# A change to a kernel

A Trainium2 kernel in raw Bass. Each change is traced through the code before it is run; then its result is given, and at the end why.

## The inputs

From the reference program:

~~~python
D_MODEL = 1024
BATCH = 1
SEQ = 256
DEPTH = 2
N_A_LAYERS = DEPTH // 2
N_B_LAYERS = DEPTH - N_A_LAYERS
DIFF_HEADS = 8
DIFF_SUB_DIM = D_MODEL // (2 * DIFF_HEADS)
DIFF_V_DIM = 2 * DIFF_SUB_DIM
SWA_Q_HEADS = 16
SWA_KV_HEADS = 2
SWA_HEAD_DIM = D_MODEL // SWA_Q_HEADS
SWA_GROUP = SWA_Q_HEADS // SWA_KV_HEADS
SWA_KV_WIDTH = SWA_KV_HEADS * SWA_HEAD_DIM
WINDOW = 128
BLOCK = 128
D_FF = 2816
ROPE_THETA = 500000.0
ROT_DIM = SWA_HEAD_DIM // 4
NORM_EPS = 1e-5
kernel_name = "yoco_diffattn_swa_sink_macaron"
_drawn_inputs = setup_inputs
def setup_inputs(seed: int = 0) -> dict:
    key = jax.random.key(seed)
    ks = iter(jax.random.split(key, 40))
    f32 = jnp.float32
    def dense(shape, fan_in):
        return jax.random.normal(next(ks), shape, f32) * (fan_in ** -0.5)
    def gain(shape):
        return 1.0 + 0.02 * jax.random.normal(next(ks), shape, f32)
    def small(shape, s):
        return s * jax.random.normal(next(ks), shape, f32)
    x = jax.random.normal(next(ks), (BATCH, SEQ, D_MODEL), f32)
    offsets = jax.random.randint(next(ks), (BATCH, 1), 0, 4096, dtype=jnp.int32)
    positions = jnp.arange(SEQ, dtype=jnp.int32)[None, :] + offsets
    return {
        "x": x,
        "positions": positions,
        "ln_ffn1": gain((DEPTH, D_MODEL)),
        "ffn1_w_gate": dense((DEPTH, D_MODEL, D_FF), D_MODEL),
        "ffn1_w_up": dense((DEPTH, D_MODEL, D_FF), D_MODEL),
        "ffn1_w_down": dense((DEPTH, D_FF, D_MODEL), D_FF),
        "ln_mix": gain((DEPTH, D_MODEL)),
        "ln_ffn2": gain((DEPTH, D_MODEL)),
        "ffn2_w_gate": dense((DEPTH, D_MODEL, D_FF), D_MODEL),
        "ffn2_w_up": dense((DEPTH, D_MODEL, D_FF), D_MODEL),
        "ffn2_w_down": dense((DEPTH, D_FF, D_MODEL), D_FF),
        "a_w_qkv": dense((N_A_LAYERS, D_MODEL, 3 * D_MODEL), D_MODEL),
        "a_w_o": dense((N_A_LAYERS, D_MODEL, D_MODEL), D_MODEL),
        "a_lambda_q1": small((N_A_LAYERS, DIFF_SUB_DIM), 0.1),
        "a_lambda_k1": small((N_A_LAYERS, DIFF_SUB_DIM), 0.1),
        "a_lambda_q2": small((N_A_LAYERS, DIFF_SUB_DIM), 0.1),
        "a_lambda_k2": small((N_A_LAYERS, DIFF_SUB_DIM), 0.1),
        "a_subln": gain((N_A_LAYERS, DIFF_V_DIM)),
        "b_w_q": dense((N_B_LAYERS, D_MODEL, D_MODEL), D_MODEL),
        "b_b_q": small((N_B_LAYERS, D_MODEL), 0.02),
        "b_sinks": small((N_B_LAYERS, SWA_Q_HEADS), 0.5),
        "b_w_o": dense((N_B_LAYERS, D_MODEL, D_MODEL), D_MODEL),
        "b_b_o": small((N_B_LAYERS, D_MODEL), 0.02),
        "kv_norm": gain((D_MODEL,)),
        "kv_w_k": dense((D_MODEL, SWA_KV_WIDTH), D_MODEL),
        "kv_b_k": small((SWA_KV_WIDTH,), 0.02),
        "kv_w_v": dense((D_MODEL, SWA_KV_WIDTH), D_MODEL),
        "kv_b_v": small((SWA_KV_WIDTH,), 0.02),
        "final_norm": gain((D_MODEL,)),
    }
def setup_inputs(seed=0):
    import zlib
    import numpy as np
    out = dict(_drawn_inputs(seed))
    spreads = {}
    factors = {'ln_ffn1': 4.238,
     'ln_ffn2': 6.343,
     'a_subln': 4.293,
     'b_b_q': 8.0,
     'b_sinks': 28.689,
     'b_b_o': 31.84,
     'kv_norm': 8.0,
     'kv_b_k': 59.708,
     'kv_b_v': 35.688,
     'final_norm': 7.506}
    for name, (base, spread) in spreads.items():
        noise = np.random.default_rng([zlib.crc32(name.encode()), seed]).standard_normal(out[name].shape)
        drawn = base * np.exp(spread * noise) if base else spread * noise
        out[name] = __import__('jax').numpy.asarray(drawn.astype(out[name].dtype))
    for name, factor in factors.items():
        out[name] = (out[name] * factor).astype(out[name].dtype)
    return out
~~~

## The kernel

This version passes the check below. Parts that the changes do not touch are left out, as marked.

~~~python
import math
from contextlib import ExitStack
import numpy as np
import concourse.bass as bass
from concourse import mybir
F32 = mybir.dt.float32
F32R = mybir.dt.float32r
BF16 = mybir.dt.bfloat16
I32 = mybir.dt.int32
ALU = mybir.AluOpType
ACT = mybir.ActivationFunctionType
AX = mybir.AxisListType
P = 128
# ... lines 14 to 18 left out
BANK = 512
UNIT = 2048
UNITS_HELD = 4
CH = 256
N_CHUNK = FF // CH
FT = FF // P
GU_UNITS = 2 * N_CHUNK
DN_UNITS = FT // 2
FFN_UNITS = GU_UNITS + DN_UNITS
# ... lines 28 to 38 left out
U_FFN1_0 = 0
U_QKV = U_FFN1_0 + FFN_UNITS
U_WO_A = U_QKV + 12
U_FFN2_0 = U_WO_A + 4
U_KV = U_FFN2_0 + FFN_UNITS
U_FFN1_1 = U_KV + 1
U_WQ = U_FFN1_1 + FFN_UNITS
U_WO_B = U_WQ + 4
U_FFN2_1 = U_WO_B + 4
N_UNITS = U_FFN2_1 + FFN_UNITS
DN_ORDER = [1, 3, 0, 5, 2, 4, 6, 7, 8, 9, 10]
SEVEN = [2, 4, 5, 6]
N_SEVEN = len(SEVEN)
SEVEN_END = SEVEN[-1] + 1
# ... lines 53 to 64 left out
        if self.turn is not None and key in self.per_turn:
# ... lines 66 to 68 left out
        self.turn, self.per_turn, self.before = turn, per_turn, dict(self.n)
# ... lines 70 to 83 left out
def trunk(nc, a, out):
    with ExitStack() as ctx:
        def sb(name, shape, dt=F32):
            return ctx.enter_context(nc.sbuf_tensor(name, shape, dt))
        def sem(name):
            return ctx.enter_context(nc.semaphore(name))
        raw = sb("raw", [P, UNITS_HELD, UNIT])
        w_hi = sb("w_hi", [P, UNITS_HELD, UNIT], F32R)
        w_lo = sb("w_lo", [P, UNITS_HELD, UNIT], F32R)
# ... lines 93 to 157 left out
        def h_sums_of(n, part, turn=None):
            if n == N_SEVEN - 1:
# ... lines 160 to 163 left out
        def h_sums_raw(n, turn=None):
            if n == N_SEVEN - 1:
# ... lines 166 to 202 left out
        s_raw = [sem(f"s_raw{i}") for i in range(UNITS_HELD)]
# ... lines 204 to 211 left out
        s_lo = sem("s_lo")
        s_used = sem("s_used")
        s_filled = sem("s_filled")
        s_read = [sem(f"s_read{b}") for b in range(8)]
        s_ident = sem("s_ident")
        s_mask = sem("s_mask")
        s_fold = sem("s_fold")
        s_trig = sem("s_trig")
        s_table = sem("s_table")
        s_lamd = sem("s_lamd")
        s_lame = sem("s_lame")
        s_res = sem("s_res")
        s_silu = sem("s_silu")
        s_turned = [sem(f"s_turned{i}") for i in range(NPOS)]
        s_bounced = [sem(f"s_bounced{i}") for i in range(NPOS)]
        s_hT = [sem(f"s_hT{i}") for i in range(NPOS)]
        s_hT_lo = [sem(f"s_hT_lo{i}") for i in range(NPOS)]
        s_last_turned = [sem(f"s_last_turned{i}") for i in range(NPOS)]
        s_last_bounced = [sem(f"s_last_bounced{i}") for i in range(NPOS)]
        s_last_hT = [sem(f"s_last_hT{i}") for i in range(NPOS)]
        s_last_lo = [sem(f"s_last_lo{i}") for i in range(NPOS)]
        s_gain_rows = sem("s_gain_rows")
        s_x_turned = [sem(f"s_x_turned{i}") for i in range(NPOS)]
        s_x_bounced = [[sem(f"s_x_bounced{i}{j}") for j in range(2)] for i in range(NPOS)]
        s_x_landed = [[sem(f"s_x_landed{i}{j}") for j in range(2)] for i in range(NPOS)]
        s_land_hi = [sem(f"s_land_hi{i}") for i in range(NPOS)]
        s_k_turned = sem("s_k_turned")
        s_k_bounced = [sem(f"s_k_bounced{j}") for j in range(2)]
        s_k_landed = [sem(f"s_k_landed{pos}") for pos in range(NPOS)]
        s_y = sem("s_y")
        s_y_hi = sem("s_y_hi")
        s_y_lo = [sem(f"s_y_lo{i}") for i in range(NPOS)]
        s_hipart = sem("s_hipart")
        s_o_hi = sem("s_o_hi")
        s_wo_half = sem("s_wo_half")
        s_last_rden = sem("s_last_rden")
        s_unit_half = sem("s_unit_half")
# ... lines 249 to 255 stand in the diff
        s_t_used = sem("s_t_used")
        s_ss = sem("s_ss")
        s_rstd = sem("s_rstd")
        s_xn = sem("s_xn")
        s_dve = sem("s_dve")
        s_pool = sem("s_pool")
        s_rope = sem("s_rope")
        s_negm = sem("s_negm")
        s_exp = sem("s_exp")
        s_mix = sem("s_mix")
        s_earg = sem("s_earg")
        s_esink = sem("s_esink")
        s_scaled = sem("s_scaled")
        s_oss = sem("s_oss")
        s_orstd = sem("s_orstd")
        s_on = sem("s_on")
        s_bo = sem("s_bo")
        s_kdup = sem("s_kdup")
        s_out = sem("s_out")
        s_part_ss = sem("s_part_ss")
        s_last_gained = sem("s_last_gained")
        s_last = sem("s_last")
        block = ctx.enter_context(nc.Block())
        def acc(pos, j):
            return 2 * pos + j
        def slot(u):
            return u % UNITS_HELD
        def own(pos):
            return slice(P * pos, P * (pos + 1))
        def per_bank(pos):
            return BANK // (P * (pos + 1))
        def rounds(pos):
            return HEADS // per_bank(pos)
        def pair(r):
            return (4, 5) if r % 2 == 0 else (6, 7)
        def round_no(pos, r):
            return r + pos * rounds(0)
# ... lines 293 to 338 left out
        def w_parts(u):
            if u == U_KV:
                return [f[:, KT:2 * KT, :].rearrange("p k s -> p (k s)") for f in (hT_hi, hT_lo)]
            return [f[:, slot(u), :] for f in (w_hi, w_lo)]
# ... lines 343 to 345 left out
        HALVED = [U_QKV + 2, U_QKV + 3, U_FFN2_1 + 2, U_FFN2_1 + 3]
# ... lines 347 to 360 left out
        def seven_no(f, n):
            return N_SEVEN * f + n + 1
        def raw_tile(u, k, j):
            return raw[:, slot(u), D * k + BANK * j:D * k + BANK * (j + 1)]
# ... lines 365 to 382 left out
        def first_full(i):
            return (s_part[0], s_part[1], s_raw[0], s_part[2], s_raw[1])[i]
        @block.tensor
        def _(pe):
# ... lines 387 to 400 left out
            def unit_ready(u, turn=None):
                pe.wait_ge(s_lo, u + 1 if turn is None else turn * UNITS_HELD + (u + 1))
            def columns_pass(u, half, pos, j, key, turn=None, part=None, name=None):
# ... lines 404 to 416 left out
                for k, i in terms:
# ... lines 418 to 424 left out
                    mm = nc.tensor.matmul(bank[b][:, :], xs[:, kt, own(pos)], ws[:, slot(u), cols],
# ... lines 426 to 434 left out
            def last_rows_pass(u, kt0, key):
                for j in range(2):
                    for k in range(2):
                        kt = kt0 + k
                        cols = slice(D * k + BANK * j, D * k + BANK * (j + 1))
                        for i, (lhs, ws) in enumerate(((hT_hi, w_hi), (hT_hi, w_lo), (hT_lo, w_hi))):
                            mm = nc.tensor.matmul(bank[acc(1, j)][:, :], lhs[:, kt, own(1)], ws[:, slot(u), cols],
# ... lines 442 to 446 left out
            def rows_pass(u, kt0, n_kt, pos, lhs_hi, lhs_lo, key, part=None, lo_ready=None, first=None):
# ... lines 448 to 456 left out
                for k in range(2) if part is None else (part,):
                    kt = kt0 + k
                    for j in range(2):
                        cols = slice(D * k + BANK * j, D * k + BANK * (j + 1))
                        for i, ws in enumerate((w_hi, w_lo)):
                            nc.tensor.matmul(bank[acc(pos, j)][:, :], lhs_hi[:, kt, own(pos)],
                                             ws[:, slot(u), cols], start=(first and kt == kt0 and i == 0),
# ... lines 464 to 466 left out
                    for j in range(2):
                        cols = slice(D * k + BANK * j, D * k + BANK * (j + 1))
                        mm = nc.tensor.matmul(bank[acc(pos, j)][:, :], lhs_lo[:, kt, own(pos)],
                                              w_hi[:, slot(u), cols], start=False, stop=(kt == n_kt - 1))
# ... lines 471 to 484 left out
            def seven(f, u, n):
                def a_tile(pos, k):
                    kt = 2 * DN_ORDER[SEVEN[n]] + k
# ... lines 488 to 490 left out
                def b_tile(k, j):
                    cols = slice(D * k + BANK * j, D * k + BANK * (j + 1))
                    return w_hi[:, slot(u), cols], w_lo[:, slot(u), cols]
# ... lines 494 to 496 left out
                begin, end = n == 0, n == N_SEVEN - 1
                pe.wait_ge(s_h_sums_lo, seven_no(f, n))
                pe.wait_ge(s_t_lo, seven_no(f, n))
# ... lines 500 to 511 left out
            def transposes(srcs, b, key, turn=None):
                take(b, turn)
                for i, src in enumerate(srcs):
# ... lines 515 to 531 left out
            def ffn(f, u0, name, next_name):
# ... lines 533 to 535 left out
                def first_tile(kt, pos):
# ... lines 537 to 546 left out
                    for i, (xs, ws) in enumerate(((xT_hi, w_hi), (xT_hi, w_lo), (xT_lo, w_hi))):
# ... lines 548 to 599 left out
                def down(ts, pos):
                    for i in ts:
# ... lines 602 to 605 left out
                        rows_pass(u0 + GU_UNITS + i, 2 * DN_ORDER[i], FT, pos, hT_hi, hT_lo, ("down", f),
# ... lines 607 to 611 left out
                for i in range(2, SEVEN_END):
                    if i in SEVEN:
                        seven(f, u0 + GU_UNITS + i, SEVEN.index(i))
# ... lines 615 to 632 left out
            def kv_pass(pos):
# ... lines 634 to 640 left out
                for kt in range(KT):
                    cols = slice(w * kt, w * (kt + 1))
                    for i, (xs, ws) in enumerate(((hT_hi, hi), (hT_hi, lo), (hT_lo, hi))):
# ... lines 644 to 649 left out
            def scores(layer, pos, r):
# ... lines 651 to 655 left out
                for i in range(n):
                    head = n * r + i
                    for c, b in enumerate(pair(r)):
# ... lines 659 to 669 left out
            def p_transposes(layer, pos, r):
# ... lines 671 to 676 left out
                for c, b in enumerate(pair(r)):
# ... lines 678 to 803 left out
            ffn(0, U_FFN1_0, "ln_ffn1_0", "ln_mix_0")
# ... lines 805 to 838 left out
            ffn(1, U_FFN2_0, "ln_ffn2_0", "kv_norm")
            kv_pass(0)
            ffn(2, U_FFN1_1, "ln_ffn1_1", "ln_mix_1")
# ... lines 842 to 867 left out
            ffn(3, U_FFN2_1, "ln_ffn2_1", None)
        @block.sync
        def _(sp):
            def load(u, parts, turn=None):
                if u >= UNITS_HELD:
                    n = u - UNITS_HELD + 1
                    sp.wait_ge(s_lo, n if turn is None else turn * UNITS_HELD + n)
                for i, (dst, src) in enumerate(parts):
                    sp.dma_start(dst, src).then_inc(s_raw[slot(u)], 16)
# ... lines 877 to 910 left out
            def ffn(f, u0, name, w_gate, w_up, w_down, l, *vectors):
                gate = w_gate[l].rearrange("(k p) f -> p k f", p=P)
                up = w_up[l].rearrange("(k p) f -> p k f", p=P)
                def unit(u, half, col, turn=None):
                    dst = raw[:, slot(u), :].rearrange("p (k g c) -> p k g c", k=4, g=2)
                    load(u, [(dst[:, :, i, :], w[:, 4 * half:4 * half + 4, bass.ds(col, CH)])
                             for i, w in enumerate((gate, up))], turn)
                for i, (kt0, kt1) in enumerate(FIRST_PARTS) if f == 0 else ():
                    dst = raw[:, kt0 // 4, BANK * (kt0 % 4):BANK * (kt0 % 4 + kt1 - kt0)].rearrange(
                        "p (k g c) -> p k g c", k=kt1 - kt0, g=2)
                    for g, w in enumerate((gate, up)):
# ... lines 922 to 934 left out
                def down(*ts):
                    view = w_down[l].rearrange("(k p) n -> p k n", p=P)
                    for i in ts:
                        u = u0 + GU_UNITS + i
                        dst = raw[:, slot(u), :].rearrange("p (k n) -> p k n", k=2)
                        if i - UNITS_HELD in SEVEN:
                            sp.wait_ge(s_t_sums, seven_no(f, SEVEN.index(i - UNITS_HELD)))
                        load(u, [(dst[:, k, :], view[:, 2 * DN_ORDER[i] + k, :]) for k in range(2)])
# ... lines 943 to 985 left out
            def rows(u0, n, w):
                view = w.rearrange("(k p) n -> p k n", p=P)
                for i in range(n):
                    dst = raw[:, slot(u0 + i), :].rearrange("p (k n) -> p k n", k=2)
# ... lines 990 to 1001 left out
            def columns(u0, n_chunks, w, name):
                view = w.rearrange("(k p) n -> p k n", p=P)
                for c in range(n_chunks):
                    for half in range(2):
                        u = u0 + 2 * c + half
                        dst = raw[:, slot(u), :].rearrange("p (k n) -> p k n", k=4)
# ... lines 1008 to 1013 left out
            def vector(name, u0):
                src = {"b_b_q": a["b_b_q"][0:1], "b_b_o": a["b_b_o"][0:1], "final_norm": a["final_norm"].unsqueeze(0)}[name]
                n = VECS.index(name)
                sp.wait_ge(s_used, u0 + GU_UNITS + SEVEN[n] + 1)
                sp.dma_start(vec[:, n, :], src.to_broadcast([P, D])).then_inc(s_vec[n], 16)
            def load_x(pos, j):
                cols = slice(BANK * j, BANK * (j + 1))
                sp.dma_start(x[:, pos, cols], a["x"][0, own(pos), cols]).then_inc(s_x[2 * pos + j], 16)
            load_x(0, 0)
            ffn(0, U_FFN1_0, "ln_ffn1_0", a["ffn1_w_gate"], a["ffn1_w_up"], a["ffn1_w_down"], 0)
            columns(U_QKV, 6, a["a_w_qkv"][0], "ln_mix_0")
            k_exchanged(0)
            rows(U_WO_A, 4, a["a_w_o"][0])
            k_exchanged(1)
            ffn(1, U_FFN2_0, "ln_ffn2_0", a["ffn2_w_gate"], a["ffn2_w_up"], a["ffn2_w_down"], 0)
            dst = raw[:, slot(U_KV), :].rearrange("p (k g c) -> p k g c", k=KT, g=2)
            load(U_KV, [(dst[:, :, i, :], a[w].rearrange("(k p) n -> p k n", p=P))
                        for i, w in enumerate(("kv_w_k", "kv_w_v"))])
            ffn(2, U_FFN1_1, "kv_norm", a["ffn1_w_gate"], a["ffn1_w_up"], a["ffn1_w_down"], 1, "b_b_q", "b_b_o")
            columns(U_WQ, 2, a["b_w_q"][0], "ln_mix_1")
            rows(U_WO_B, 4, a["b_w_o"][0])
            ffn(3, U_FFN2_1, "ln_ffn2_1", a["ffn2_w_gate"], a["ffn2_w_up"], a["ffn2_w_down"], 1, "final_norm")
            sp.wait_ge(s_xn, 1)
            sp.dma_start(out[0, own(0), :], xn[:, 0, :]).then_inc(s_out, 16)
            sp.wait_ge(s_xn, 2)
            sp.dma_start(out[0, own(1), BANK:D], xn[:, 1, BANK:D]).then_inc(s_out, 16)
            sp.wait_ge(s_out, 16 * 3)
        @block.gpsimd
        def _(pool):
            t = Tally()
            def link(ins):
                ins.then_inc(s_pool, 1)
                pool.wait_ge(s_pool, t.next("pool"))
            link(nc.gpsimd.memset(ident[:, :], 0.0))
            nc.gpsimd.affine_select(out=ident[:, :], in_=ident[:, :], compare_op=ALU.not_equal, fill=1.0,
                                    base=0, pattern=[[-1, P]], channel_multiplier=1).then_inc(s_ident, 1)
            nc.gpsimd.memset(mhalf[:, :], -0.5).then_inc(s_ident, 1)
            pool.wait_ge(s_ident, 2)
            def norm_scale(pos):
                pool.wait_ge(s_ss, t.next("ss"))
                link(nc.gpsimd.tensor_scalar(ms[:, pos:pos + 1], ss[:, pos:pos + 1], 1.0 / D, EPS,
# ... lines 1055 to 1060 stand in the diff
                link(nc.gpsimd.memset(m, 0.0))
            for m in (mask_a, mask_b):
                nc.gpsimd.affine_select(out=m[:, 1, :], in_=m[:, 1, :], compare_op=ALU.is_ge, fill=MASKED,
                                        base=0, pattern=[[-1, P]], channel_multiplier=1).then_inc(s_mask, 1)
            nc.gpsimd.affine_select(out=mask_b[:, 0, :], in_=mask_b[:, 0, :], compare_op=ALU.is_gt, fill=MASKED,
                                    base=0, pattern=[[1, P]], channel_multiplier=-1).then_inc(s_mask, 1)
            for i in range(ROT // 2):
# ... lines 1068 to 1073 stand in the diff
            for i, name in enumerate(("a_lambda_q1", "a_lambda_k1", "a_lambda_q2", "a_lambda_k2")):
                pool.dma_start(lams[:, i, :], a[name][0:1].to_broadcast([P, HD])).then_inc(s_small, 16)
            pool.dma_start(gsub[:, :], a["a_subln"][0:1].to_broadcast([P, KVW])).then_inc(s_small, 16)
            pool.dma_start(sinks[:, :], a["b_sinks"][0:1].to_broadcast([P, 2 * HEADS])).then_inc(s_small, 16)
            for i, name in enumerate(("kv_b_k", "kv_b_v")):
                pool.dma_start(bkv[:, KVW * i:KVW * (i + 1)],
                               a[name].unsqueeze(0).to_broadcast([P, KVW])).then_inc(s_small, 16)
            for i, name in enumerate(RAW):
                src = {"ln_mix_0": a["ln_mix"][0], "ln_ffn2_0": a["ln_ffn2"][0], "kv_norm": a["kv_norm"],
                       "ln_ffn1_1": a["ln_ffn1"][1], "ln_mix_1": a["ln_mix"][1], "ln_ffn2_1": a["ln_ffn2"][1]}[name]
                pool.dma_start(gain_rows[KT * i:KT * (i + 1), :],
                               src.rearrange("(k p) -> k p", p=P)).then_inc(s_gain_rows, 16)
            pool.wait_ge(s_pos, 32)
            link(nc.gpsimd.tensor_copy(pos_f[:, :], pos_i[:, :]))
            for pos in range(NPOS):
                link(nc.gpsimd.tensor_scalar(ang[:, pos, :], inv_freq[:, :], pos_f[:, pos:pos + 1], None, ALU.mult))
            NEAREST = 1.5 * 2.0 ** 23
            for unit in (4096.0, 1.0):
                link(nc.gpsimd.tensor_scalar(turns[:, :, :], ang[:, :, :], 1.0 / (2 * math.pi * unit), NEAREST,
                                             ALU.mult, ALU.add))
                link(nc.gpsimd.tensor_scalar(turns[:, :, :], turns[:, :, :], -NEAREST, None, ALU.add))
                for part in split_2pi():
                    link(nc.gpsimd.tensor_scalar(whole[:, :, :], turns[:, :, :], part * unit, None, ALU.mult))
                    link(nc.gpsimd.tensor_tensor(ang[:, :, :], ang[:, :, :], whole[:, :, :], ALU.subtract))
            PI = 3.1415925
            nc.gpsimd.tensor_scalar(ang[:, :, :], ang[:, :, :], PI, -PI, ALU.min, ALU.max).then_inc(s_fold, 1)
            pool.wait_ge(s_small, 16 * 8)
            pairs = lams.rearrange("p (i e) d -> p i e d", e=2)
            link(nc.gpsimd.tensor_tensor(lamp, pairs[:, :, 0, :], pairs[:, :, 1, :], ALU.mult))
            w = HD // 2
            while w:
                dst = lamd[:, :].unsqueeze(2) if w == 1 else lamp[:, :, 0:w]
                ins = nc.gpsimd.tensor_tensor(dst, lamp[:, :, 0:w], lamp[:, :, w:2 * w], ALU.add)
                if w > 1:
                    link(ins)
                w //= 2
            ins.then_inc(s_lamd, 1)
# ... lines 1111 to 1114 left out
            link(nc.gpsimd.tensor_scalar(cos2[:, :, 0, :], turns[:, :, :], -2.0, 1.0, ALU.mult, ALU.add))
# ... lines 1116 to 1118 left out
            link(nc.gpsimd.tensor_tensor(neglam[:, :], lame[:, 1:2], lame[:, 0:1], ALU.subtract))
            nc.gpsimd.tensor_scalar(neglam[:, :], neglam[:, :], -LAMBDA_INIT, None, ALU.add).then_inc(s_table, 1)
            def rope(view, n, pos):
                half = ROT // 2
                c = cos2[:, pos, :, :].rearrange("p a b -> p (a b)").unsqueeze(1).to_broadcast([P, n, ROT])
                straight, crossed = rot[:, 0, 0:n, :], rot[:, 1, 0:n, :]
                if t.last("rope"):
                    pool.wait_ge(s_rope, t.last("rope"))
                nc.gpsimd.tensor_tensor(straight, view[:, :, 0:ROT], c, ALU.mult).then_inc(s_pool, 1)
                t.next("pool")
                for i in range(2):
                    nc.gpsimd.tensor_tensor(crossed[:, :, half * i:half * (i + 1)],
                                            view[:, :, half * (1 - i):half * (2 - i)],
                                            sin2[:, pos, i:i + 1, :].to_broadcast([P, n, half]),
                                            ALU.mult).then_inc(s_pool, 1)
                    t.next("pool")
                pool.wait_ge(s_pool, t.last("pool"))
                return nc.gpsimd.tensor_tensor(view[:, :, 0:ROT], straight, crossed, ALU.add)
            norm_scale(0)
            norm_scale(1)
            pool.wait_ge(s_table, TABLES)
            for which, view in enumerate((q_a, k_a)):
                for pos in range(NPOS):
                    for j in range(2):
                        in_sbuf(pool, ("qkv", which, j, pos))
                        cols = slice(BANK * j, BANK * (j + 1))
                        rope(view[:, pos, cols].rearrange("p (g d) -> p g d", d=HD), HEADS, pos).then_inc(s_rope, 1)
                        t.next("rope")
            def sub_norm_scale(pos, j):
                heads = slice(4 * j, 4 * j + 4)
                pool.wait_ge(s_oss, half_no(pos, j))
                link(nc.gpsimd.tensor_scalar(oms[:, pos, heads], oss[:, pos, heads], 1.0 / (2 * HD), EPS,
                                             ALU.mult, ALU.add))
                nc.gpsimd.tensor_tensor(orstd[:, pos, heads], oms[:, pos, heads], mhalf[:, 0:4],
                                        ALU.pow).then_inc(s_orstd, 1)
            for pos in range(NPOS):
                for j in range(2):
# ... lines 1156 to 1161 stand in the diff
                in_sbuf(pool, ("kv", pos))
                keys = kvb[:, pos, 0:KVW].rearrange("p (g d) -> p g d", d=HD)
                link(rope(keys, 2, pos))
# ... lines 1165 to 1170 stand in the diff
                for j in range(2):
                    in_sbuf(pool, ("q_b", j, pos))
                    cols = slice(BANK * j, BANK * (j + 1))
                    rope(xn[:, pos, cols].rearrange("p (g d) -> p g d", d=HD), HEADS, pos).then_inc(s_rope, 1)
# ... lines 1175 to 1180 stand in the diff
        @block.scalar
        def _(act):
            act.dma_start(first_rows, a["ln_ffn1"][0, :].rearrange("(k p) -> k p", p=P)).then_inc(s_first_rows, 16)
            first_up = a["ffn1_w_up"][0].rearrange("(k p) f -> p k f", p=P)
            for kt in range(2):
                act.dma_start(tile_of(raw, kt)[:, CH:2 * CH], first_up[:, kt, 0:CH]).then_inc(first_full(kt), 16)
            def split(u, turn=None):
                if u >= N_UNITS:
                    return
                grow = 0 if turn is None else turn
                act.wait_ge(s_raw[slot(u)], grow * 32 + 32 * (u // UNITS_HELD + 1))
                if u >= UNITS_HELD:
                    n = u - UNITS_HELD + 1
# ... lines 1194 to 1200 stand in the diff
                nc.scalar.activation(t_of(t_split, n, 0), t_of(t_raw, n, 1), ACT.Copy).then_inc(s_t_hi, 1)
            def h_sums_high(f, n, turn=None):
                if (f, n) == (2, N_SEVEN - 1):
                    act.wait_ge(s_kdup, 2)
                act.wait_ge(s_h_sums, seven_no(f, n) if turn is None else turn + seven_no(f, 0))
                nc.scalar.activation(h_sums_of(n, 0, turn), h_sums_raw(n, turn), ACT.Copy).then_inc(s_h_sums_hi, 1)
            t = Tally()
            def junk_free():
                for key, done in (("ss", s_ss), ("oss", s_oss)):
                    if t.last(key):
                        act.wait_ge(done, t.last(key))
            def square(pos, key=None):
                if key is None:
                    for j in range(2):
                        act.wait_ge(s_x[2 * pos + j], 16)
                else:
                    in_sbuf(act, (*key, pos, 1))
                junk_free()
                t.next("ss")
                nc.scalar.activation(junk[:, :], x[:, pos, :], ACT.Square,
                                     accum_out=ss[:, pos:pos + 1]).then_inc(s_ss, 1)
            def x_hi(name, key=None):
                for j in range(2):
                    if name == "kv_norm":
                        act.wait_ge(s_y, j + 1)
                    else:
                        in_sbuf(act, ("xT", *key, j))
                    nc.scalar.activation(x_parts(name)[0][:, 4 * j:4 * j + 4, own(0)],
                                         y_of(name, j).rearrange("p (t s) -> p t s", t=4),
                                         ACT.Copy).then_inc(s_y_hi, 1)
            def landed_hi(name, pos, j):
                act.wait_ge(s_x_landed[pos][j], 16 * H_READS * (move_no(name, pos) + 1))
                for kt in range(4 * j, 4 * j + 4):
                    nc.scalar.activation(squares(x_parts(name)[0], pos, kt), landed_tile(pos, kt), ACT.Copy,
                                         scale=gain_column(name, kt)).then_inc(s_land_hi[pos], 1)
            def ffn(f, u0, name, aside=None):
                def silu_gate(pos, j, g, turn=None):
# ... lines 1238 to 1240 left out
                    else:
                        n = u0 + 4 * g + 2 * j + 2
                        act.wait_ge(s_used, n if turn is None else turn * UNITS_HELD + n)
# ... lines 1244 to 1303 left out
                h_sums_high(f, N_SEVEN - 1)
# ... lines 1305 to 1316 left out
                act.wait_ge(s_used, u0 + GU_UNITS + SEVEN_END)
# ... lines 1318 to 1401 left out
            ffn(0, U_FFN1_0, "ln_ffn1_0", tables)
# ... lines 1403 to 1494 left out
            next_phase(0, U_FFN2_0, "ln_ffn2_0")
            ffn(1, U_FFN2_0, "ln_ffn2_0")
# ... lines 1497 to 1499 left out
            split(U_FFN1_1)
            x_hi("ln_ffn1_1", ("down", 1))
            split(U_FFN1_1 + 1)
            split(U_FFN1_1 + 2)
            square(1, ("down", 1))
            split(U_FFN1_1 + 3)
            ffn(2, U_FFN1_1, "ln_ffn1_1")
# ... lines 1507 to 1522 left out
            split(U_WO_B + 2)
            transposed(qT[:, 4:8, own(1)], acc(1, 0), ("qT_b", 1, 1))
            o_hi(1, 0, 1)
            exps(1, 1, 1, (0,))
            p_transposed(1, 1, 0)
            exps(1, 1, 1, (1,))
            split(U_WO_B + 3)
            p_transposed(1, 1, 1)
            exps(1, 1, 2)
            o_hi(1, 1, 0)
            exps(1, 1, 3)
            scaled(1, 3)
            p_transposed(1, 1, 2)
            p_transposed(1, 1, 3)
            next_phase(1, U_FFN2_1, "ln_ffn2_1")
            ffn(3, U_FFN2_1, "ln_ffn2_1")
            square(0, ("down", 3))
            act.wait_ge(s_ss, t.last("ss"))
            for j in range(2):
                cols = slice(BANK * j, BANK * (j + 1))
                act.wait_ge(s_res, j + 1)
                nc.scalar.activation(junk[:, cols], x[:, 1, cols], ACT.Square, scale=1.0 / 32.0,
                                     accum_out=ss_part[:, j:j + 1]).then_inc(s_part_ss, 1)
            act.wait_ge(s_last_gained, 1)
            act.wait_ge(s_rstd, rstd_count("final_norm", 1))
            nc.scalar.activation(xn[:, 1, 0:BANK], xn[:, 1, 0:BANK], ACT.Copy, scale=rstd[:, 1:2]).then_inc(s_last, 1)
            act.wait_ge(s_last, 1)
            act.dma_start(out[0, own(1), 0:BANK], xn[:, 1, 0:BANK]).then_inc(s_out, 16)
        @block.vector
        def _(dve):
            t = Tally()
            def link(ins):
                ins.then_inc(s_dve, 1)
                dve.wait_ge(s_dve, t.next("dve"))
            def split(u, turn=None):
                if u >= N_UNITS:
                    return
# ... lines 1560 to 1569 stand in the diff
                elif n == 1:
                    for pos in range(NPOS):
                        dve.wait_ge(s_bounced[pos], block_no(f, H_BLOCKS - 1) * 16)
# ... lines 1573 to 1579 stand in the diff
                nc.vector.tensor_tensor(t3, t2, raw_tile(u, 0, 0), ALU.subtract).then_inc(s_t_sums, 1)
            def t_low(f, n):
                dve.wait_ge(s_t_hi, seven_no(f, n))
                nc.vector.tensor_tensor(t_of(t_split, n, 1), t_of(t_raw, n, 1), t_of(t_split, n, 0).bitcast(F32),
                                        ALU.subtract).then_inc(s_t_lo, 1)
            def h_sum(f, n, turn=None):
                def a_tile(pos, k):
                    return a_copy[pos][:, P * k:P * (k + 1)]
                def s_raw_tile(i):
                    return h_sums_raw(n, turn)[:, P * (i - 1):P * i]
                dve.wait_ge(s_dve, t.last("dve"))
                link(nc.vector.tensor_tensor(s_raw_tile(1), a_tile(1, 0), a_tile(1, 1), ALU.subtract))
                link(nc.vector.tensor_tensor(s_raw_tile(2), a_tile(0, 0), s_raw_tile(1), ALU.subtract))
                nc.vector.tensor_tensor(s_raw_tile(3), a_tile(1, 0), a_tile(0, 0), ALU.subtract)
                nc.vector.tensor_tensor(s_raw_tile(4), a_tile(0, 1), s_raw_tile(2),
                                        ALU.subtract).then_inc(s_h_sums, 1)
            def a_copied(pos):
                nc.vector.tensor_copy(a_copy[pos].rearrange("p (t q s) -> p t q s", t=2, q=4),
                                      landed[pos].rearrange("p (q t s) -> p t q s", q=4, t=4)[:, 0:2, :, :]
                                      ).then_inc(s_dve, 1)
                t.next("dve")
            def h_sum_low(f, n, turn=None):
                dve.wait_ge(s_h_sums_hi, seven_no(f, n) if turn is None else turn + seven_no(f, 0))
                nc.vector.tensor_tensor(h_sums_of(n, 1, turn), h_sums_raw(n, turn), h_sums_of(n, 0, turn).bitcast(F32),
                                        ALU.subtract).then_inc(s_h_sums_lo, 1)
            def seven_added(f):
                def counted(ins):
                    ins.then_inc(s_dve, 1)
                    t.next("dve")
                def into_x(pos, j, src, scale):
                    cols = slice(BANK * j, BANK * (j + 1))
                    return nc.vector.scalar_tensor_tensor(out=x[:, pos, cols], in0=src, scalar=scale,
                                                          in1=x[:, pos, cols], op0=ALU.mult, op1=ALU.add)
                in_sbuf(dve, ("seven", f, 4))
                nc.vector.tensor_tensor(p6_less, bank[5][:, :], p1_copy, ALU.subtract).then_inc(s_read[5], 1)
                counted(into_x(0, 0, p1_copy, 0.5))
                in_sbuf(dve, ("seven", f, 5))
                nc.vector.tensor_tensor(p5_more, bank[7][:, :], p6_less, ALU.add).then_inc(s_read[7], 1)
# ... lines 1618 to 1627 left out
            def split_half(u, part, first=s_wo_half):
# ... lines 1629 to 1631 left out
                nc.vector.tensor_tensor(lo[:, cols], raw[:, slot(u), cols], hi[:, cols].bitcast(F32),
                                        ALU.subtract).then_inc((first, s_lo)[part], 1)
            def x_gained(name, key, last=True):
                for j, b in enumerate(x_banks(0)):
# ... lines 1636 to 1656 left out
            def residual_turned(key, pos, scale, u_last, u_between=None):
# ... lines 1658 to 1661 left out
                for j in range(2):
                    cols = slice(BANK * j, BANK * (j + 1))
                    nc.vector.scalar_tensor_tensor(out=x[:, pos, cols], in0=bank[acc(pos, j)][:, :], scalar=scale,
                                                   in1=x[:, pos, cols], op0=ALU.mult,
                                                   op1=ALU.add).then_inc(s_read[acc(pos, j)], 1)
# ... lines 1667 to 1674 left out
            def residual(key, pos, scale, u_last):
# ... lines 1676 to 1679 left out
                for j in range(2):
                    cols = slice(BANK * j, BANK * (j + 1))
                    nc.vector.scalar_tensor_tensor(out=x[:, pos, cols], in0=bank[acc(pos, j)][:, :], scalar=scale,
                                                   in1=x[:, pos, cols], op0=ALU.mult,
                                                   op1=ALU.add).then_inc(s_read[acc(pos, j)], 1)
# ... lines 1685 to 1699 left out
            def add_bias(dst, pos, b, w, bias):
                nc.vector.scalar_tensor_tensor(out=dst, in0=bank[b][:, 0:w], scalar=rstd[:, pos:pos + 1], in1=bias,
                                               op0=ALU.mult, op1=ALU.add).then_inc(s_read[b], 1)
            def ffn(f, u0, name):
# ... lines 1704 to 1734 left out
                def turn_of(g, turn=None):
# ... lines 1736 to 1753 left out
                    split(u0 + 4 * g + 6, turn)
                    split(u0 + 4 * g + 7, turn)
                    mul(1, 1)
                    h_turned(1, g, 0 if turn is None else turn)
                    h_lo(0, g, 0 if turn is None else turn)
                    mul(0, 0)
                    if turn is not None:
                        h_sum(f, 0, turn)
                        dve.wait_ge(s_h_sums, turn + seven_no(f, 0))
                    if g < 4:
                        a_copied(0)
                    if turn is not None:
                        h_sum_low(f, 0, turn)
                def first_turn():
                    dve.wait_ge(s_rstd, rstd_count(name, 0))
                    mul(0, 0)
                    dve.wait_ge(s_rstd, rstd_count(name, 1))
                    mul(1, 0)
                    split(4)
                    split(5)
                    split(6)
                    mul(0, 1)
                    h_turned(0, 0)
                    mul(1, 1)
                    split(7)
                    h_turned(1, 0)
                    h_lo(0, 0)
                    mul(0, 0)
                    a_copied(0)
                if f == 0:
                    first_turn()
                else:
                    dve.wait_ge(s_rstd, rstd_count(name, 0))
                    mul(0, 0)
                    turn_of(0)
                with dve.Fori(0, LOOP_TURNS) as turn:
                    t.enter(turn, {"silu": 4, "hipart": 2, "dve": 4})
# ... lines 1791 to 1797 stand in the diff
                split(u0 + 24)
# ... lines 1799 to 1816 stand in the diff
                t_low(f, 3)
                split(u0 + 29)
                h_last_lo(0)
                h_last_lo(1)
                for i in range(30, 33):
                    split(u0 + i)
                seven_added(f)
            def maxima(layer, pos, r, cs=(0, 1)):
                n, keys = per_bank(pos), P * (pos + 1)
                mask = (mask_a, mask_b)[layer][:, 1 - pos:2, :].rearrange("p b k -> p (b k)")
                if (layer, pos, r) == (0, 0, 0):
                    dve.wait_ge(s_mask, 3)
                p = probs[r % 2].rearrange("p (i c k) -> p i c k", i=n, c=2)
                if layer == 1 and r >= 2:
                    dve.wait_ge(s_filled, filled["pT", layer, pos, r - 2, 1])
                elif layer == 1 and pos == 1:
                    dve.wait_ge(s_filled, filled["pT", layer, 0, r, 1])
                for c in cs:
                    b = pair(r)[c]
                    dve.wait_ge(s_filled, filled["scores", layer, pos, r, c])
                    for i in range(n):
                        head = n * r + i
                        least = -MASKED if layer == 0 else negsink[:, 2 * head + c:2 * head + c + 1]
                        ins = nc.vector.tensor_tensor_reduce(p[:, i, c, :], bank[b][:, keys * i:keys * (i + 1)], mask,
                                                             -SCALE, least, ALU.add, ALU.min, negm[:, pos, head, c:c + 1])
                        ins.then_inc(s_negm if i < n - 1 else s_read[b], 1)
            def k_turn(pos, j):
                dve.wait_ge(s_rope, rotated("k_a", pos, j))
                nc.vector.transpose(k_turned[pos][j].rearrange("p (q t s) -> p t q s", q=4, t=4),
                                    k_a[:, pos, BANK * j:BANK * (j + 1)].rearrange("p (t q s) -> p t q s", t=4, q=4)
                                    ).then_inc(s_k_turned, 1)
            def combine(pos, r):
                n, keys = per_bank(pos), P * (pos + 1)
                heads = slice(n * r, n * (r + 1))
                dve.wait_ge(s_exp, exp_count(0, pos, r, 1))
                link(nc.vector.reciprocal(rden[:, pos, heads, :], den[:, pos, heads, :]))
                link(nc.vector.scalar_tensor_tensor(out=coef[:, pos, heads], in0=den[:, pos, heads, 0],
# ... lines 1854 to 1856 left out
                for i in range(n):
                    head = n * r + i
                    ins = nc.vector.scalar_tensor_tensor(out=a_mix[:, r % 2, keys * i:keys * (i + 1)],
                                                         in0=p[:, i, 1, :], scalar=coef[:, pos, head:head + 1],
                                                         in1=p[:, i, 0, :], op0=ALU.mult, op1=ALU.add)
                ins.then_inc(s_mix, 1)
            def reciprocals(pos, r):
# ... lines 1864 to 1866 left out
                link(nc.vector.tensor_tensor(den[:, pos, heads, :], den[:, pos, heads, :],
                                             sink_e[:, pos, heads, :], ALU.add))
# ... lines 1869 to 1976 left out
            ffn(0, U_FFN1_0, "ln_ffn1_0")
# ... lines 1978 to 2013 left out
            next_phase(0, U_FFN2_0, "ln_ffn2_0")
            ffn(1, U_FFN2_0, "ln_ffn2_0")
# ... lines 2016 to 2020 left out
            split(U_FFN1_1)
            x_lo("ln_ffn1_1")
            residual_turned(("down", 1), 1, 0.5, U_KV - 1, U_FFN1_1 + 1)
# ... lines 2024 to 2026 left out
            split(U_FFN1_1 + 2)
            split(U_FFN1_1 + 3)
            ffn(2, U_FFN1_1, "ln_ffn1_1")
# ... lines 2030 to 2040 left out
            def sink_minus_max(pos, r):
                in_sbuf(dve, ("scores", 1, pos, r, 1))
                heads = slice(per_bank(pos) * r, per_bank(pos) * (r + 1))
                nc.vector.tensor_tensor(sink_e[:, pos, heads, :], negm[:, pos, heads, :],
                                        sinks[:, :].rearrange("p (h c) -> p h c", c=2)[:, heads, :],
                                        ALU.add).then_inc(s_earg, 1)
            def biased(pos):
# ... lines 2048 to 2050 left out
                nc.vector.tensor_tensor(x[:, pos, :], x[:, pos, :], vec[:, vo, :], ALU.add).then_inc(s_bo, 1)
# ... lines 2052 to 2084 left out
            next_phase(1, U_FFN2_1, "ln_ffn2_1")
            ffn(3, U_FFN2_1, "ln_ffn2_1")
# ... lines 2087 to 2092 left out
            for j in range(2):
# ... lines 2094 to 2098 left out
                nc.vector.scalar_tensor_tensor(out=x[:, 1, cols], in0=bank[acc(1, j)][:, :], scalar=0.5,
                                               in1=x[:, 1, cols], op0=ALU.mult, op1=ALU.add).then_inc(s_res, 1)
# ... lines 2101 to 2105 left out
            nc.vector.tensor_scalar(ms[:, 1:2], ss_part[:, 0:1], ss_part[:, 1:2], EPS, ALU.add,
                                    ALU.add).then_inc(s_part_ss, 1)
# ... lines 2108 to 2110 left out
_INS = ["x", "positions", "ln_ffn1", "ffn1_w_gate", "ffn1_w_up", "ffn1_w_down", "ln_mix", "ln_ffn2",
        "ffn2_w_gate", "ffn2_w_up", "ffn2_w_down", "a_w_qkv", "a_w_o", "a_lambda_q1", "a_lambda_k1",
# ... lines 2113 to 2127 left out
~~~

## The check

Each version is built for the chip and then run in the instruction-level simulator with its race detector on. The run must end, and the outputs must be finite and agree with the reference within bounds. A version can fail by a data race, a semaphore race, a deadlock, NaN or inf, wrong values, a read of memory that it has not written, or a refusal by the build. The simulator fills memory that was never written with NaN and refuses most reads of bytes that still belong to an earlier tile.

## Change 1, to the kernel above

~~~diff
--- before.py
+++ after.py
@@ -249,7 +249,7 @@
         s_h_sums = sem("s_h_sums")
         s_h_sums_hi = sem("s_h_sums_hi")
         s_h_sums_lo = sem("s_h_sums_lo")
-        s_t1 = sem("s_t1")
+        s_t1 = [sem(f"s_t1_{n}") for n in range(N_SEVEN)]
         s_t_sums = sem("s_t_sums")
         s_t_hi = sem("s_t_hi")
         s_t_lo = sem("s_t_lo")
@@ -1055,6 +1055,13 @@
                                              ALU.mult, ALU.add))
                 nc.gpsimd.tensor_tensor(rstd[:, pos:pos + 1], ms[:, pos:pos + 1], mhalf[:, 0:1],
                                         ALU.pow).then_inc(s_rstd, 1)
+            def first_sums(f, u0, w_down):
+                for n, i in enumerate(SEVEN):
+                    u = u0 + GU_UNITS + i
+                    pool.wait_ge(s_raw[slot(u)], 32 * (u // UNITS_HELD + 1))
+                    row = 2 * P * DN_ORDER[i]
+                    pool.dma_start(raw_tile(u, 0, 1), w_down[row:row + P, 0:BANK],
+                                   accum_op=ALU.add).then_inc(s_t1[n], 16)
             norm_scale(0)
             norm_scale(1)
             for m in (mask_a[:, :, :], mask_b[:, :, :]):
@@ -1068,6 +1075,7 @@
                 freq = float(np.float32(THETA ** (-2.0 * i / ROT)))
                 nc.gpsimd.memset(inv_freq[:, i:i + 1], freq).then_inc(s_pool, 1)
                 t.next("pool")
+            first_sums(0, U_FFN1_0, a["ffn1_w_down"][0])
             pool.wait_ge(s_last_hT[1], 16 * H_READS)
             for pos in range(NPOS):
                 pool.dma_start(pos_i[:, pos:pos + 1], a["positions"][0, own(pos)].unsqueeze(1)).then_inc(s_pos, 16)
@@ -1156,6 +1164,7 @@
                     sub_norm_scale(pos, j)
             norm_scale(0)
             norm_scale(1)
+            first_sums(1, U_FFN2_0, a["ffn2_w_down"][0])
             norm_scale(0)
             norm_scale(1)
             for pos in range(NPOS):
@@ -1165,6 +1174,7 @@
                 for e in range(2):
                     ins = nc.gpsimd.tensor_copy(kdup[:, pos, :, e, :], keys)
                 ins.then_inc(s_kdup, 1)
+            first_sums(2, U_FFN1_1, a["ffn1_w_down"][1])
             norm_scale(0)
             norm_scale(1)
             for pos in range(NPOS):
@@ -1175,6 +1185,7 @@
                     t.next("rope")
             norm_scale(0)
             norm_scale(1)
+            first_sums(3, U_FFN2_1, a["ffn2_w_down"][1])
             norm_scale(0)
             pool.wait_ge(s_part_ss, 3)
             nc.gpsimd.tensor_tensor(rstd[:, 1:2], ms[:, 1:2], mhalf[:, 0:1], ALU.pow).then_inc(s_rstd, 1)
@@ -1194,7 +1205,7 @@
                     act.wait_ge(s_used, n if turn is None else turn * UNITS_HELD + n)
                 nc.scalar.activation(w_parts(u)[0], raw[:, slot(u), :], ACT.Copy).then_inc(s_hi, 1)
             def split_with_t1(u, f, n):
-                act.wait_ge(s_t1, seven_no(f, n))
+                act.wait_ge(s_t1[n], 16 * (f + 1))
                 split(u)
             def t_high(f, n):
                 act.wait_ge(s_t_sums, seven_no(f, n))
@@ -1560,10 +1571,6 @@
                 dve.wait_ge(s_hi, u + 1 if turn is None else turn * UNITS_HELD + (u + 1))
                 hi, lo = w_parts(u)
                 nc.vector.tensor_tensor(lo, raw[:, slot(u), :], hi.bitcast(F32), ALU.subtract).then_inc(s_lo, 1)
-            def t_first(f, u, n):
-                dve.wait_ge(s_raw[slot(u)], 32 * (u // UNITS_HELD + 1))
-                nc.vector.tensor_tensor(raw_tile(u, 0, 1), raw_tile(u, 0, 1), raw_tile(u, 0, 0),
-                                        ALU.add).then_inc(s_t1, 1)
             def t_sums(f, u, n):
                 if n == 0:
                     dve.wait_ge(s_used, u - SEVEN[0])
@@ -1573,7 +1580,7 @@
                         dve.wait_ge(s_last_bounced[pos], (f + 1) * 16)
                 else:
                     dve.wait_ge(s_t_used, seven_no(f, n - 2))
-                dve.wait_ge(s_t1, seven_no(f, n))
+                dve.wait_ge(s_t1[n], 16 * (f + 1))
                 t2, t4, t3 = [t_of(t_raw, n, 1)[:, BANK * i:BANK * (i + 1)] for i in range(3)]
                 link(nc.vector.tensor_tensor(t2, raw_tile(u, 0, 1), raw_tile(u, 1, 1), ALU.add))
                 nc.vector.tensor_tensor(t4, t2, raw_tile(u, 1, 0), ALU.add)
@@ -1791,7 +1798,6 @@
                     turn_of(1, turn)
                 t.leave(LOOP_TURNS)
                 turn_of(4)
-                t_first(f, u0 + 24, 0)
                 h_last_turned(0)
                 dve.wait_ge(s_turned[1], block_no(f, H_BLOCKS - 1))
                 h_sum(f, N_SEVEN - 1)
@@ -1799,18 +1805,15 @@
                 mul(1, 0, 5)
                 h_last_turned(1)
                 t_sums(f, u0 + 24, 0)
-                t_first(f, u0 + 26, 1)
                 split(u0 + 25)
                 t_low(f, 0)
                 t_sums(f, u0 + 26, 1)
-                t_first(f, u0 + 27, 2)
                 split(u0 + 26)
                 t_low(f, 1)
                 h_sum_low(f, N_SEVEN - 1)
                 split(u0 + 27)
                 t_sums(f, u0 + 27, 2)
                 h_lo(1, 4)
-                t_first(f, u0 + 28, 3)
                 t_low(f, 2)
                 t_sums(f, u0 + 28, 3)
                 split(u0 + 28)
~~~

### Trace

1. The diff, hunk by hunk.
- `s_t1` becomes four semaphores, `s_t1_0` to `s_t1_3`.
- `first_sums(f, u0, w_down)` is new on the pool queue: per n it waits on `s_raw[slot(u)]`, then issues an accumulating DMA from HBM into `raw_tile(u, 0, 1)` and adds 16 to `s_t1[n]`.
- Four calls stand in the pool stream: after `inv_freq`, after the ln_ffn2_0 scales, after `kdup`, and after the ln_ffn2_1 scales.
- `split_with_t1` on ACT waits `s_t1[n] >= 16 * (f + 1)`.
- `t_first` is removed from DVE, and `t_sums` gets the new wait.
- The four `t_first` calls go.

2. Semaphore count. Three more are taken. The printed declarations come to roughly a hundred, and the Trainium skill gives 256 per NeuronCore, of which some are reserved. A few declarations are left out, but not many lines of them. Closed.

3. Values. `raw_tile(u, 0, 1)` is `raw[:, slot, 512:1024]`. The removed add made it raw01 + raw00. Tile 00 is loaded by `view[:, 2 * DN_ORDER[i] + k, :]` with k = 0, so partition p holds weight row 128 * 2 * DN_ORDER[i] + p, columns 0 to 511. The new source is `row = 2 * P * DN_ORDER[i]`, `w_down[row:row + P, 0:BANK]`. For n = 0, i = 2, DN_ORDER is 0 and the rows are 0:128. For n = 1, i = 4, it is 2, rows 512:640. For n = 3, i = 6, it is 4, rows 1024:1152. These are the same numbers. The arguments are ffn1[0], ffn2[0], ffn1[1], ffn2[1], matching the four `ffn` calls on SP.

4. Operand legality. Source and destination are fp32 [128, 512], unit step, with no repeated element. The Trainium skill's DMA page ties per-element accumulate to GpSimd's software queue, and this is issued from there. The destination is SBUF. The row is 512 elements, and there is no cast. Closed.

5. Does the accumulate start before the plain load has landed? For f = 0 the units are 24, 26, 27, 28 in slots 0, 2, 3, 0. The waits are 224, 224, 224, 256. Each down unit is loaded by two DMAs of 16, so slot 0 reaches 224 after unit 24 and 256 after unit 28. The removed `t_first` used the identical expression, `32 * (u // UNITS_HELD + 1)`. Can an increment of unit 28 help fill the wait for unit 24? Its load waits `s_t_sums >= 1`, and `t_sums(…, 0)` waits `s_t1[0] >= 16`, which comes from the DMA issued after the pool passed 224. No.

6. Does anything touch the bytes while the accumulate is in flight? The same page warns that another write landing in between is lost and asks for the earlier DMA's semaphore. Writers: the next load of each slot is i = 6, 8, 9, 10, and i - 4 = 2, 4, 5, 6 are all in SEVEN, so each waits `s_t_sums`, hence `s_t1[n]`. Readers: `t_sums` waits `s_t1[n]` directly. ACT reads the whole slot in `split_with_t1` after its wait; the call sites are left out, but the definition's use for these units is untouched. DVE's split waits `s_hi`, which follows ACT. Tiles 00, 10 and 11 are read in `t_sums` with no direct `s_raw` wait now; the chain load → `s_raw` → pool wait → DMA → `s_t1[n]` → DVE covers them.

7. Semaphore order on `s_t1[n]`. One DMA per n per f, so no two in-flight DMAs share one; that is why the array exists. Targets are 16, 32, 48, 64. The increment for f + 1 is issued only after a load of a later unit in the slot, which is after `s_lo`, after both ACT's and DVE's waits for f. On full 16 the data has landed, as the skill states. Closed.

8. Does the pool, now held until unit 28 is loaded, block something needed before that? For f = 0 it comes after both norm scales, and afterwards the pool gives `s_fold`, `s_lamd`, tables and gain rows. ACT takes `tables` as an aside at a line that is left out. In the passing version `s_fold` already followed `s_last_hT[1]`. That needs `h_last_turned(1)`, which follows DVE's `split(u0 + 24)` and hence ACT's split of 24. So ACT cannot be placed at the aside before splitting 24. From there unit 28 needs `s_lo >= 25`, which is that DVE split, and `s_t_sums >= 1`, which is `t_sums(…, 0)` straight after `h_last_turned(1)`. Its waits are `s_used >= 22`, the `s_dve` link and `s_t1[0]`; none needs the later pool code. Units 26 and 27 need `s_lo` of 23 and 24. No cycle through the printed lines.

9. f = 1. The pool reaches the call after the ln_ffn2_0 scales, which `ffn(1)` needs for its first `mul` of each pos. The next `norm_scale(0)` serves x after the down product, whose seven-part sums are later than unit 28. Closed.

10. f = 2. The pool must finish `kdup` of pos 1 first. Before the change DVE's `t_sums(…, 0)` did not depend on that. Could the kv evacuation on DVE sit after `t_sums`? The DVE tail from `turn_of(4)` to `seven_added(f)` is printed and has no kv work. ACT's `h_sums_high(2, 3)` waits `s_kdup` of 2 and `h_sum_low(f, 3)` in that tail waits on it, so the evacuation cannot follow `ffn(2)` either. It therefore precedes `t_sums(…, 0)`. The rope's waits are on the pool's own semaphores and `in_sbuf`. The call does not close a cycle.

11. f = 3. The call follows both ln_ffn2_1 scales. Final `norm_scale(0)` waits for `square(0, ("down", 3))`, after all down units. Closed.

12. Neighbours on DVE. `t_first` had one wait, on `s_raw`, and one increment, on `s_t1`; both are replaced. It did not touch `s_dve`, so `t.next("dve")` counts stand, and the `Fori` increments (`"dve": 4`) are unaffected. Its only completion wait that later instructions could lean on was the one on `s_raw`. `t_sums(…, 1)` waits for `s_bounced`, and the n - 2 wait on `s_t_used` guards reuse of `t_raw` for n = 2, 3; both remain.

13. Neighbours on the pool. Before the first call, the `inv_freq` memsets are counted with `t.next("pool")` and later `link` waits on the running total; the DMAs do not touch `s_pool`. `kdup` copies and the DMA share no bytes. DVE's port lock can delay the software descriptors, but only for an instruction's length.

14. Weighing. No certain fault is found. The riskiest new access is the accumulate into `raw_tile(u, 0, 1)`, closed before it by `pool.wait_ge(s_raw[slot(u)], …)` and after it by `dve.wait_ge(s_t1[n], 16 * (f + 1))` with the load's `s_t_sums` wait. The remaining risk is a cycle through omitted ACT or SP lines. The forecast is a pass.

Verdict before the run: it passes the check (chance of passing: 84 in 100).

### Result

The version passed the check.

## Why change 1 passed

A near version failed with a semaphore race:

~~~text
SemaphoreRace: Pool (I-4919) increments semaphore 188:s_t1 from 16 to 32 and is not ordered after Activation (I-5391)'s wait for it >= 16, which can be met by Pool (I-4917) (incremented it to 16) and also by this update: on hardware the wait may pass after either.
~~~

From that version to this one:

~~~diff
--- before.py
+++ after.py
@@ -250,5 +250,5 @@
         s_h_sums_hi = sem("s_h_sums_hi")
         s_h_sums_lo = sem("s_h_sums_lo")
-        s_t1 = sem("s_t1")
+        s_t1 = [sem(f"s_t1_{n}") for n in range(N_SEVEN)]
         s_t_sums = sem("s_t_sums")
         s_t_hi = sem("s_t_hi")
@@ -1062,5 +1062,5 @@
                     row = 2 * P * DN_ORDER[i]
                     pool.dma_start(raw_tile(u, 0, 1), w_down[row:row + P, 0:BANK],
-                                   accum_op=ALU.add).then_inc(s_t1, 16)
+                                   accum_op=ALU.add).then_inc(s_t1[n], 16)
             norm_scale(0)
             norm_scale(1)
@@ -1206,5 +1206,5 @@
                 nc.scalar.activation(w_parts(u)[0], raw[:, slot(u), :], ACT.Copy).then_inc(s_hi, 1)
             def split_with_t1(u, f, n):
-                act.wait_ge(s_t1, 16 * seven_no(f, n))
+                act.wait_ge(s_t1[n], 16 * (f + 1))
                 split(u)
             def t_high(f, n):
@@ -1581,5 +1581,5 @@
                 else:
                     dve.wait_ge(s_t_used, seven_no(f, n - 2))
-                dve.wait_ge(s_t1, 16 * seven_no(f, n))
+                dve.wait_ge(s_t1[n], 16 * (f + 1))
                 t2, t4, t3 = [t_of(t_raw, n, 1)[:, BANK * i:BANK * (i + 1)] for i in range(3)]
                 link(nc.vector.tensor_tensor(t2, raw_tile(u, 0, 1), raw_tile(u, 1, 1), ALU.add))
~~~

The tightest place is the count that says an accumulating DMA has landed. `first_sums` issues four such DMAs per `f`. Units 24 and 26 can both be in raw slots at once, so the pool can issue n = 1 before ACT or DVE has passed its wait for n = 0.

The near version put all four on one `s_t1` and waited `16 * seven_no(f, n)`. Its run reports that Pool (I-4919) raises `s_t1` from 16 to 32 without being ordered after Activation's wait for >= 16, which Pool (I-4917) can also meet. These are likely n = 1 and n = 0 of f = 0.

The passing version uses `.then_inc(s_t1[n], 16)` with waits of `16 * (f + 1)`. The next increment of the same semaphore then belongs to the next `f`. Its DMA waits for a load of the next `f`, and that load waits for an `s_lo` count beyond the splits of this `f`'s units, which come after ACT's and DVE's waits. For n = 0 of f = 1 the unit is 73 and its load waits for `s_lo` of 70.

The rule comes from the message. The Trainium skill's DMA page gives the chip side: engines finish independently, so two DMAs in flight on one semaphore can fill a wait early.

The bytes are ordered by `pool.wait_ge(s_raw[slot(u)], ...)` before the accumulate. After it come the `s_t1[n]` waits and `sp.wait_ge(s_t_sums, ...)` before the slot is reloaded.

The trace in hindsight. The forecast was right. Step 7 decided it: one DMA per n and f on each semaphore, with targets 16, 32, 48, 64. That is the difference from the near version. Steps 5 and 6 close the data side.

Step 3 is false in one value: "For n = 3, i = 6, it is 4, rows 1024:1152". `DN_ORDER[6]` is 6, so the rows are 1536:1664; rows 1024:1152 belong to n = 2, i = 5. Its conclusion stands, because load and accumulate use the same `DN_ORDER[i]`.

Step 7 is loose in "a later unit in the slot": for n = 0 the unit is 24, slot 0, at f = 0 and 73, slot 1, at f = 1. The order holds all the same, because `s_lo` counts the units of all slots.

Steps 6, 8 and 10 rested partly on left-out lines: ACT's call sites, the aside with `tables`, and the kv evacuation. The pass settles for the checker the doubt about a cycle that step 14 kept open.

To carry over. When a compute step that signalled by 1 is replaced by a series of DMAs, check whether a second DMA can increment the same semaphore before every waiter has passed the first count, without being ordered after the increments that count is made of; with a semaphore per n, check also that its next use is ordered after all those waits or after the increments they counted.
